# A change to a kernel

A Trainium2 kernel in Tile. Each change is traced through the code before it is run; then its result is given, and at the end why.

## The inputs

From the reference program:

~~~python
D_MODEL = 1024
BATCH = 1
SEQ = 256
DEPTH = 2
HEAD_DIM = 64
BLOCK = 128
WINDOW = 128
A_Q_HEADS = 8
A_KV_HEADS = 2
A_GROUP = A_Q_HEADS // A_KV_HEADS
B_HEADS = 4
B_V_DIM = 2 * HEAD_DIM
D_FF = 2816
RMS_EPS = 1e-6
NEG_INF = -1e30
A_Q_COLS = A_Q_HEADS * HEAD_DIM
A_KV_COLS = A_KV_HEADS * HEAD_DIM
B_QK_COLS = B_HEADS * 2 * HEAD_DIM
B_V_COLS = B_HEADS * B_V_DIM
IN_COLS = A_Q_COLS + 2 * A_KV_COLS + 2 * B_QK_COLS + B_V_COLS
MIX_WIDTH = A_Q_COLS + B_V_COLS
SPLITS = list(np.cumsum([A_Q_COLS, A_KV_COLS, A_KV_COLS, B_QK_COLS, B_QK_COLS]))
kernel_name = "hybrid_swa_sink_diffattn_alibi_macaron"
_drawn_inputs = setup_inputs
def setup_inputs(seed: int = 0) -> dict:
    key = jax.random.key(seed)
    ks = jax.random.split(key, 24)
    f32 = jnp.float32
    def nrm(k, shape, scale):
        return jax.random.normal(k, shape, f32) * scale
    def gain(k, shape):
        return 1.0 + 0.02 * jax.random.normal(k, shape, f32)
    return {
        "x": jax.random.normal(ks[0], (BATCH, SEQ, D_MODEL), f32),
        "ffn1_norm": gain(ks[1], (DEPTH, D_MODEL)),
        "ffn1_w_gate": nrm(ks[2], (DEPTH, D_MODEL, D_FF), D_MODEL ** -0.5),
        "ffn1_w_up": nrm(ks[3], (DEPTH, D_MODEL, D_FF), D_MODEL ** -0.5),
        "ffn1_w_down": nrm(ks[4], (DEPTH, D_FF, D_MODEL), D_FF ** -0.5),
        "mix_norm": gain(ks[5], (DEPTH, D_MODEL)),
        "w_in": nrm(ks[6], (DEPTH, D_MODEL, IN_COLS), D_MODEL ** -0.5),
        "sink": nrm(ks[7], (DEPTH, A_Q_HEADS), 0.5),
        "lam_q1": nrm(ks[8], (DEPTH, HEAD_DIM), 0.1),
        "lam_k1": nrm(ks[9], (DEPTH, HEAD_DIM), 0.1),
        "lam_q2": nrm(ks[10], (DEPTH, HEAD_DIM), 0.1),
        "lam_k2": nrm(ks[11], (DEPTH, HEAD_DIM), 0.1),
        "diff_subln": gain(ks[12], (DEPTH, B_V_DIM)),
        "w_out": nrm(ks[13], (DEPTH, MIX_WIDTH, D_MODEL), MIX_WIDTH ** -0.5),
        "ffn2_norm": gain(ks[14], (DEPTH, D_MODEL)),
        "ffn2_w_gate": nrm(ks[15], (DEPTH, D_MODEL, D_FF), D_MODEL ** -0.5),
        "ffn2_w_up": nrm(ks[16], (DEPTH, D_MODEL, D_FF), D_MODEL ** -0.5),
        "ffn2_w_down": nrm(ks[17], (DEPTH, D_FF, D_MODEL), D_FF ** -0.5),
        "final_norm": gain(ks[18], (D_MODEL,)),
    }
def setup_inputs(seed=0):
    import zlib
    import numpy as np
    out = dict(_drawn_inputs(seed))
    spreads = {}
    factors = {'ffn1_norm': 4.012,
     'sink': 47.0,
     'lam_q1': 2.725,
     'diff_subln': 18.475,
     'ffn2_norm': 5.64,
     'final_norm': 8.422,
     'lam_k2': 4.095}
    for name, (base, spread) in spreads.items():
        noise = np.random.default_rng([zlib.crc32(name.encode()), seed]).standard_normal(out[name].shape)
        drawn = base * np.exp(spread * noise) if base else spread * noise
        out[name] = __import__('jax').numpy.asarray(drawn.astype(out[name].dtype))
    for name, factor in factors.items():
        out[name] = (out[name] * factor).astype(out[name].dtype)
    return out
~~~

## The kernel

This version passes the check below. Lines that stand in the diff are not repeated here, as marked.

~~~python
import math
from contextlib import ExitStack
import concourse.bass as bass
import concourse.tile as tile
from concourse import mybir
from concourse.masks import make_identity
from concourse._compat import with_exitstack
F32 = mybir.dt.float32
F32R = mybir.dt.float32r
AF = mybir.ActivationFunctionType
ALU = mybir.AluOpType
P = 128
D = 1024
S = 256
DEPTH = 2
FF = 2816
KC = D // P
FC = FF // P
HB = 4
EPS = 1e-6
QA, KA, VA, QB, KB, VB = 0, 512, 640, 768, 1280, 1792
BIG = 1e33
# ... lines 23 to 28 stand in the diff
    nc = tc.nc
    pe, act, dve, pool, sp = nc.tensor, nc.scalar, nc.vector, nc.gpsimd, nc.sync
    const = ctx.enter_context(tc.tile_pool(name="const", bufs=1))
# ... lines 32 to 44 stand in the diff
        return tp.tile(list(shape), dt, tag=tag, bufs=bufs, name=nm_(tag))
    f = lambda t: t.bitcast(F32)
# ... lines 47 to 52 stand in the diff
    def plain(w, c0, n, k0=0, kn=None):
        src = rows(w, c0, n, k0, kn)
        kn = src.shape[1]
        return (kn, n, lambda t: [(t, src)])
    def emit_load(i):
        kn, n, moves = specs[i]
# ... lines 59 to 73 stand in the diff
            else:
                views = [(raw.rearrange("p k (s c d) -> p c k s d", s=2, c=2)[:, c, a:b],
                          hi.rearrange("p k (c s d) -> p c k s d", s=2, c=2)[:, c, a:b],
# ... lines 77 to 90 stand in the diff
        def ffn_specs(wg, wu, wd, last):
            for b in range(FC // 2):
                specs.append(plain(wg[l], b * 256, 256))
                specs.append(plain(wu[l], b * 256, 256))
            if not last:
                for j in range(4):
                    for k0 in (0, 8, 16):
                        specs.append(plain(wd[l], j * 256, 256, k0, min(8, FC - k0)))
            else:
                for j in range(2):
                    for k0 in range(0, FC, 4):
# ... lines 102 to 119 stand in the diff
                return [
                    (t[0:64, 0:4], wo[0:256, c].rearrange("(k p) n -> p k n", p=64)),
                    (t[64:128, 0:4], wo[256:512, c].rearrange("(k p) n -> p k n", p=64)),
                    (t[:, 4:8], wo[512:1024, c].rearrange("(k p) n -> p k n", p=P)),
# ... lines 124 to 148 stand in the diff
    pool.iota(dist_i, pattern=[[P, 2], [-1, S]], base=0, channel_multiplier=1)
    distB = const.tile([P, 2, S], F32, name="distB")
    distA = const.tile([P, 2, S], F32, name="distA")
    dflat = distB.rearrange("p a b -> p (a b)")
    aflat = distA.rearrange("p a b -> p (a b)")
    dve.tensor_copy(aflat, dist_i)
    dve.scalar_tensor_tensor(dflat, in0=aflat, scalar=-1.0, in1=aflat, op0=ALU.mult, op1=ALU.max)
    dve.tensor_scalar(aflat, dflat, 128.5, BIG, op0=ALU.is_gt, op1=ALU.mult)
    dve.tensor_tensor(aflat, aflat, dflat, op=ALU.add)
    qscA = const.tile([P, 4], F32, name="qscA")
    qscB = const.tile([P, 4], F32, name="qscB")
    slopeA = [2.0 ** -(h + 1) for h in range(8)]
    slopeB = [2.0 ** -(2 * (h + 1)) for h in range(4)]
    for c in range(4):
        pool.memset(qscA[0:64, c:c + 1], -0.125 / slopeA[c])
        pool.memset(qscA[64:128, c:c + 1], -0.125 / slopeA[c + 4])
        pool.memset(qscB[:, c:c + 1], -0.125 / slopeB[c])
    snk = const.tile([P, DEPTH, 4, 2, 2], F32, name="snk")
    snk_in = const.tile([P, DEPTH * 8], F32, name="snk_in")
    pool.dma_start(snk_in, sink.rearrange("l h -> (l h)").partition_broadcast(P))
    sv = snk_in.rearrange("p (l s c) -> p l c s", l=DEPTH, s=2)
    for t in range(2):
        for l in range(DEPTH):
            pool.tensor_copy(snk[:, l, :, t, :], sv[:, l])
    nsnk = const.tile([P, DEPTH, 4, 2, 2], F32, name="nsnk")
    pool.tensor_scalar(nsnk.rearrange("p a b c d -> p (a b c d)"), snk.rearrange("p a b c d -> p (a b c d)"),
                       -1.0, 0.0, op0=ALU.mult, op1=ALU.add)
    lam_init = [0.8 - 0.6 * math.exp(-0.3 * l) for l in range(DEPTH)]
    lin = const.tile([P, 4, DEPTH * 64], F32, name="lin")
    for i, a in enumerate((lq1, lk1, lq2, lk2)):
        pool.dma_start(lin[:, i], a.rearrange("l d -> (l d)").partition_broadcast(P))
    lsum = const.tile([P, 2, DEPTH], F32, name="lsum")
    lpr = const.tile([P, 2, DEPTH * 64], F32, name="lpr")
    nlam = const.tile([P, DEPTH], F32, name="nlam")
    gsub = const.tile([P, DEPTH], F32, name="gsub")
    def make_lam():
        for i in range(2):
            pool.tensor_tensor(lpr[:, i], lin[:, 2 * i], lin[:, 2 * i + 1], op=ALU.mult)
        dve.tensor_reduce(lsum.rearrange("p a b -> p (a b)"),
                          lpr.rearrange("p a (l d) -> p (a l) d", l=DEPTH), axis=mybir.AxisListType.X, op=ALU.add)
        lex = const.tile([P, 2, DEPTH], F32, name="lex")
        act.activation(lex, lsum, AF.Exp)
        dve.tensor_tensor(nlam, lex[:, 1], lex[:, 0], op=ALU.subtract)
        for l in range(DEPTH):
            dve.tensor_scalar_add(nlam[:, l:l + 1], nlam[:, l:l + 1], -lam_init[l])
            dve.tensor_scalar_mul(gsub[:, l:l + 1], gcol[:, 48 + l:49 + l], 1.0 - lam_init[l])
    xt = const.tile([P, KC, S], F32, name="xt")
    def wide(acc, w, j, xs, kcs, first, last):
        hi, lo = w
        for i, (wk, xk) in enumerate(kcs):
            wh = hi[:, wk, j * P:(j + 1) * P]
            wl = lo[:, wk, j * P:(j + 1) * P]
            xv = xs[xk // 2][:, xk % 2]
            pe.matmul(acc, lhsT=wh, rhs=xv, start=first and i == 0, stop=False)
            pe.matmul(acc[:, 0:S], lhsT=wl, rhs=xv[:, 0:S], start=False, stop=last and i == len(kcs) - 1)
    def both(sl, n=2):
        c = tmp()
        t = tmp()
        act.copy(c[:, :n], sl[:, :n, S:512])
        dve.tensor_tensor(t[:, :n], sl[:, :n, 0:S], c[:, :n], op=ALU.add)
        return t
    def split(dst, src, scale=None):
        act.copy(dst[:, :, 0:S], src)
        dve.tensor_tensor(dst[:, :, S:512], src, f(dst[:, :, 0:S]), op=ALU.subtract)
    def bc(r, n=2):
        return r.unsqueeze(1).to_broadcast([P, n, S])
    class Norm:
        def __init__(self, g0):
            self.g0, self.xs = g0, []
            self.acc = tmp("acc", 2, (P, S))
        def pair(self, j):
            xs = blk()
            for i in range(2):
                g = gcol[:, self.g0 + 2 * j + i:self.g0 + 2 * j + i + 1]
                act.activation(xs[:, i, 0:S], xt[:, 2 * j + i], AF.Identity, scale=g)
                dve.scalar_tensor_tensor(xs[:, i, S:512], in0=xt[:, 2 * j + i], scalar=g, in1=f(xs[:, i, 0:S]),
                                         op0=ALU.mult, op1=ALU.subtract)
# ... lines 226 to 238 stand in the diff
            dve.tensor_scalar(ms, sl[:, 0, 0:2], 1.0 / D, EPS, op0=ALU.mult, op1=ALU.add)
            self.r = tmp("r", 2, (P, 2))
            pool.tensor_tensor(self.r, ms, mhalf[:, 0:2], op=ALU.pow)
            dg = tmp("dg", 1, (P, S))
            for t in range(2):
                dve.tensor_scalar_mul(dg[:, t * P:(t + 1) * P], ident, self.r[:, t:t + 1])
            pe.matmul(sl[:, 1, 0:S], lhsT=ones, rhs=dg, start=True, stop=True)
            self.R = tmp("R", 2, (P, S))
            act.copy(self.R, sl[:, 1, 0:S])
            self.hR = tmp("hR", 2, (P, S))
            act.mul(self.hR, sl[:, 1, 0:S], 0.5)
# ... lines 250 to 272 stand in the diff
        def finish(gs, us):
            g = both(gs)
            dve.tensor_tensor(g, g, bc(norm.R), op=ALU.mult)
            act.activation(g, g, AF.Silu)
            u = both(us)
            dve.tensor_tensor(u, u, g, op=ALU.mult)
            h = blk()
            split(h, u)
            hT.append(h)
        for b in range(FC // 2):
            if b == 0:
                wg = weights()
                wu = weights()
                gs, us = first_groups(norm, (wg, wu))
            else:
                gs = group(norm, weights())
                us = group(norm, weights())
            finish(gs, us)
# ... lines 291 to 347 stand in the diff
                    c = slice(a * 256, a * 256 + 256)
                    dve.tensor_tensor_reduce(out=e[:, t, c], in0=sl[:, t, c], in1=dist[:, t], scale=slopes[a],
# ... lines 350 to 419 stand in the diff
            for hh in range(2):
                for t in range(2):
                    for kc in range(2):
                        pe.transpose(tsl[:, kc, hh * 256 + t * P:hh * 256 + (t + 1) * P],
                                     a_b[2 * hp + hh][:, t, kc * P:(kc + 1) * P], ident)
            aT = blk(F32)
            act.copy(aT[:, 0], tsl[:, 0])
            dve.tensor_copy(aT[:, 1], tsl[:, 1])
            for hh in range(2):
                h = 2 * hp + hh
# ... lines 430 to 448 stand in the diff
            for a in range(2):
                for t in range(2):
                    for kc in range(2):
                        pe.transpose(tsl[:, kc, a * 256 + t * P:a * 256 + (t + 1) * P],
                                     p_a[c][:, t, a * 256 + kc * P:a * 256 + (kc + 1) * P], ident)
# ... lines 454 to 468 stand in the diff
                pe.transpose(tsl[:, h // 2, (h % 2) * 256 + t * P:(h % 2) * 256 + (t + 1) * P],
                             on[:, t, h * P:(h + 1) * P], ident)
        for hp in range(2):
            src = tsl[:, hp].rearrange("p (a n) -> p a n", a=2)
            dst = oT[2 + hp]
            act.activation(dst[:, :, 0:S], src, AF.Copy, scale=gsub[:, l:l + 1])
            dve.scalar_tensor_tensor(dst[:, :, S:512], in0=src, scalar=gsub[:, l:l + 1], in1=f(dst[:, :, 0:S]),
# ... lines 476 to 484 stand in the diff
        for w, s in ((w0, s0), (w1, s1)):
            for i in range(2):
                wide(s[:, i], w, i, oT, ka, True, False)
        for j, w, s in ((0, w0, s0), (1, w1, s1)):
            for i in range(2):
# ... lines 490 to 519 stand in the diff
        sl = slot()
        for c in range(KC):
            pe.transpose(sl[:, c // 4, (c % 4) * P:(c % 4 + 1) * P], xt[:, c, t * P:(t + 1) * P], ident)
        act.copy(xk[t][:, 0], sl[:, 0])
        dve.tensor_copy(xk[t][:, 1], sl[:, 1])
    gf = blk(F32)
    sp.dma_start(gf.rearrange("p a n -> p (a n)"), nf.partition_broadcast(P))
    ss = tmp("fss", 1, (P, 2, 2))
    for j in range(2):
        sl = slot()
        for k0 in range(0, FC, 4):
            hi, lo = weights()
            n = min(4, FC - k0)
            order = [(k, t) for k in range(n) for t in range(2)] if k0 + 4 < FC else [(k, t) for t in range(2) for k in range(n)]
            for k, t in order:
                kk = k0 + k
                hv = hT[kk // 2][:, kk % 2]
                hh, hl = hv[:, t * P:(t + 1) * P], hv[:, S + t * P:S + (t + 1) * P]
                pe.matmul(sl[:, t], lhsT=hh, rhs=hi[:, k], start=kk == 0, stop=False)
                pe.matmul(sl[:, t], lhsT=hl, rhs=hi[:, k], start=False, stop=False)
                pe.matmul(sl[:, t], lhsT=hh, rhs=lo[:, k], start=False, stop=kk == FC - 1)
        for t in range(2):
            dve.scalar_tensor_tensor(xk[t][:, j], in0=sl[:, t], scalar=norm2.hr[:, t:t + 1], in1=xk[t][:, j],
                                     op0=ALU.mult, op1=ALU.add)
            jk = tmp("tmp", 5)
            act.activation(jk.rearrange("p a n -> p (a n)"), xk[t][:, j], AF.Square, accum_out=ss[:, t, j:j + 1])
    rf = tmp("rf", 1, (P, 2))
    for t in range(2):
        dve.tensor_tensor(rf[:, t:t + 1], ss[:, t, 0:1], ss[:, t, 1:2], op=ALU.add)
        dve.tensor_scalar(rf[:, t:t + 1], rf[:, t:t + 1], 1.0 / D, EPS, op0=ALU.mult, op1=ALU.add)
        pool.tensor_tensor(rf[:, t:t + 1], rf[:, t:t + 1], mhalf[:, 0:1], op=ALU.pow)
        ob = blk(F32)
        for j in range(2):
            dve.scalar_tensor_tensor(ob[:, j], in0=xk[t][:, j], scalar=rf[:, t:t + 1], in1=gf[:, j],
                                     op0=ALU.mult, op1=ALU.mult)
            sp.dma_start(out[0, t * P:(t + 1) * P, j * 512:(j + 1) * 512], ob[:, j])
_INS = ["x", "ffn1_norm", "ffn1_w_gate", "ffn1_w_up", "ffn1_w_down", "mix_norm", "w_in", "sink",
        "lam_q1", "lam_k1", "lam_q2", "lam_k2", "diff_subln", "w_out",
        "ffn2_norm", "ffn2_w_gate", "ffn2_w_up", "ffn2_w_down", "final_norm"]
_OUTS = [((1, S, D), "float32")]
def kernel(**inputs):
    import numpy as _np
    import concourse.bacc as _bacc
    import concourse.tile as _tile
    from concourse import mybir as _mybir
    from concourse.bass_utils import run_bass_kernel_spmd as _run
    nc = _bacc.Bacc("TRN2", target_bir_lowering=False, num_devices=1)
    arrays, args = {}, []
    for name in _INS:
        a = _np.ascontiguousarray(inputs[name])
        arrays[f"in_{name}_dram"] = a
        args.append(nc.dram_tensor(f"in_{name}_dram", a.shape, _mybir.dt.from_np(a.dtype), kind="ExternalInput").ap())
    for i, (shape, dtype) in enumerate(_OUTS):
        dt = _mybir.dt.from_np(_np.dtype(dtype))
        args.append(nc.dram_tensor(f"out_{i}_dram", shape, dt, kind="ExternalOutput").ap())
    with _tile.TileContext(nc) as tc:
        trunk(tc, *args)
    r = _run(nc, [arrays], core_ids=[0])
    got = tuple(r.results[0][f"out_{i}_dram"] for i in range(len(_OUTS)))
    return got[0]
~~~

## The check

Each version is built for the chip and then run in the instruction-level simulator with its race detector on. The run must end, and the outputs must be finite and agree with the reference within bounds. A version can fail by a data race, a semaphore race, a deadlock, NaN or inf, wrong values, a read of memory that it has not written, or a refusal by the build. The simulator fills memory that was never written with NaN and refuses most reads of bytes that still belong to an earlier tile. Tile gives a tile its slot at its first write; tiles of one tag take their slots in the order in which the code first writes them, while other ready work may be reordered; a deadlock over slots is found when the kernel is built. The race detector takes semaphore waits and drains, with what follows from them, as order. Queue order serves between TensorE's matmuls and transposes, except in the row-tile case below; on another engine it does not order a compute instruction's write after an earlier compute instruction's read, whatever the distance. It also counts as data races, when nothing orders them, two engines on one PSUM bank and 32-partition quadrant, reads included; two matmuls from different row tiles of one tiling mode into one bank and quadrant; and two Pool instructions in which different Q7 cores both read or both write the same 16 partitions, the cores being counted from each operand's start partition. A wait on an engine's compute instruction covers its earlier compute instructions. Most reads of SBUF or PSUM bytes last written under another tensor's name are refused, padding included.

## Change 1, to the kernel above

~~~diff
--- before.py
+++ after.py
@@ -23,6 +23,7 @@
 LOOK = 2
 N_RAW, N_HI, N_LO = 3, 3, 3
 N_S4 = 18
+N_PS = 3
 @with_exitstack
 def trunk(ctx: ExitStack, tc: tile.TileContext, x, n1, g1, u1, d1, nm, w_in, sink,
           lq1, lk1, lq2, lk2, subln, w_out, n2, g2, u2, d2, nf, out):
@@ -32,13 +33,15 @@
     wp = ctx.enter_context(tc.tile_pool(name="wp", bufs=1))
     s4 = ctx.enter_context(tc.tile_pool(name="s4", bufs=N_S4))
     tp = ctx.enter_context(tc.tile_pool(name="tp", bufs=1))
-    ps = ctx.enter_context(tc.tile_pool(name="ps", bufs=4, space=bass.MemoryType.PSUM))
+    ps = ctx.enter_context(tc.tile_pool(name="ps", bufs=1, space=bass.MemoryType.PSUM))
     uid = [0]
     def nm_(s):
         uid[0] += 1
         return f"{s}_{uid[0]}"
     def slot():
-        return ps.tile([P, 2, 512], F32, tag="ps", name=nm_("ps"))
+        return ps.tile([P, 2, 512], F32, tag="ps", bufs=N_PS, name=nm_("ps"))
+    def bank():
+        return ps.tile([P, 2, S], F32, tag="pb", bufs=8 - 2 * N_PS, name=nm_("pb"))
     def blk(dt=F32R):
         return s4.tile([P, 2, 512], dt, tag="s4", name=nm_("s4"))
     def tmp(tag="tmp", bufs=5, shape=(P, 2, 256), dt=F32):
@@ -47,6 +50,7 @@
     specs = []
     loaded = {}
     paired = set()
+    pooled = set()
     def rows(w, c0, n, k0=0, kn=None):
         kn = (w.shape[0] // P if kn is None else kn)
         return w[k0 * P:(k0 + kn) * P, c0:c0 + n].rearrange("(k p) n -> p k n", p=P)
@@ -59,15 +63,14 @@
         raw = wp.tile([P, kn, n], F32, tag="raw", bufs=N_RAW, name=nm_("raw"))
         hi = wp.tile([P, kn, n], F32R, tag="whi", bufs=N_HI, name=nm_("whi"))
         lo = wp.tile([P, kn, n], F32R, tag="wlo", bufs=N_LO, name=nm_("wlo"))
-        cuts = [0, kn // 2, kn]
-        if i == 0:
-            cuts = [0, 2, 4, 8]
-            for a, b in zip(cuts, cuts[1:]):
-                for dst, src in moves(raw[:, a:b]):
-                    sp.dma_start(dst, src[:, a:b])
-        else:
-            for dst, src in moves(raw):
+        cuts = [0, kn // 2, kn] if i > 1 else [0, 2, 4, 6, 8]
+        for dst, src in moves(raw):
+            if i > 1:
                 sp.dma_start(dst, src)
+            else:
+                for a, b in zip(cuts, cuts[1:]):
+                    sp.dma_start(dst[:, a:b], src[:, a:b])
+                    yield
         for a, b in zip(cuts, cuts[1:]):
             if i not in paired:
                 views = [(raw[:, a:b], hi[:, a:b], lo[:, a:b])]
@@ -77,14 +80,18 @@
                           lo.rearrange("p k (c s d) -> p c k s d", s=2, c=2)[:, c, a:b]) for c in range(2)]
             for r_, h_, l_ in views:
                 act.copy(h_, r_)
-                dve.tensor_tensor(l_, r_, f(h_), op=ALU.subtract)
+                eng = pool if i in pooled and a > 0 else dve
+                eng.tensor_tensor(l_, r_, f(h_), op=ALU.subtract)
+            if i < 2:
+                yield
         loaded[i] = (hi, lo)
     nxt = [0, 0]
     def weights():
         i = nxt[0]
         nxt[0] += 1
         while nxt[1] <= min(i + LOOK, len(specs) - 1):
-            emit_load(nxt[1])
+            for _ in emit_load(nxt[1]):
+                pass
             nxt[1] += 1
         return loaded.pop(i)
     for l in range(DEPTH):
@@ -102,18 +109,17 @@
                         specs.append(plain(wd[l], j * 512, 512, k0, min(4, FC - k0)))
         ffn_specs(g1, u1, d1, False)
         wi = w_in[l]
-        for c0 in (KB, KB + 256, QB, QB + 256):
+        mixed = len(specs)
+        for c0 in (KB, KB + 256, QB, QB + 256, KA):
             specs.append(plain(wi, c0, 256))
         for c in range(2):
             def qa_moves(t, c=c, wi=wi):
                 return [(t[:, :, h * P:(h + 1) * P], rows(wi, QA + h * 256 + c * P, P)) for h in range(2)]
             paired.add(len(specs))
             specs.append((KC, 256, qa_moves))
-        specs.append(plain(wi, KA, 128))
-        for k0, kn in ((0, 3), (3, 3), (6, 2)):
-            def v_moves(t, k0=k0, kn=kn, wi=wi):
-                return [(t[:, :, 0:P], rows(wi, VA, P, k0, kn)), (t[:, :, P:640], rows(wi, VB, 512, k0, kn))]
-            specs.append((kn, 640, v_moves))
+        for k0 in (0, 4):
+            specs.append(plain(wi, VB, 512, k0, 4))
+        pooled.update(range(mixed, len(specs)))
         for j in range(4):
             def o_moves(t, j=j, wo=w_out[l]):
                 c = slice(j * 256, (j + 1) * 256)
@@ -124,25 +130,27 @@
                 ]
             specs.append((8, 256, o_moves))
         ffn_specs(g2, u2, d2, l == DEPTH - 1)
+    NG = 6 * KC + 2
+    grow = const.tile([NG, P], F32, name="grow")
+    for i, g in enumerate((n1, nm, n2)):
+        act.dma_start(grow[i * 16:(i + 1) * 16], g.rearrange("l (k p) -> (l k) p", p=P))
+    act.dma_start(grow[48:50], subln)
     xin = [blk(F32) for _ in range(2)]
-    for h in range(2):
-        for t in range(2):
-            sp.dma_start(xin[t][:, h], x[0, t * P:(t + 1) * P, h * 512:(h + 1) * 512])
-    emit_load(0)
-    nxt[1] = 1
+    xin = [xin[j // 2][:, j % 2].rearrange("p (t d) -> p t d", t=2) for j in range(4)]
+    early = [emit_load(0), emit_load(1)]
+    for j in range(4):
+        sp.dma_start(xin[j], x[0].rearrange("(t p) d -> p t d", p=P)[:, :, j * 256:(j + 1) * 256])
+        for e in early:
+            next(e)
+    nxt[1] = 2
     ident = const.tile([P, P], F32, name="ident")
     make_identity(nc, ident)
     ones = const.tile([P, P], F32, name="ones")
     pool.memset(ones, 1.0)
     mhalf = const.tile([P, 8], F32, name="mhalf")
     pool.memset(mhalf, -0.5)
-    NG = 6 * KC + 2
-    grow = const.tile([NG, P], F32, name="grow")
-    for i, g in enumerate((n1, nm, n2)):
-        pool.dma_start(grow[i * 16:(i + 1) * 16], g.rearrange("l (k p) -> (l k) p", p=P))
-    pool.dma_start(grow[48:50], subln)
     gcol = const.tile([P, NG], F32, name="gcol")
-    gsl = slot()
+    gsl = bank()
     pe.transpose(gsl[:, 0, 0:NG], grow, ident[:NG, :NG])
     dve.tensor_copy(gcol, gsl[:, 0, 0:NG])
     dist_i = const.tile([P, 512], mybir.dt.int32, name="dist_i")
@@ -226,13 +234,14 @@
             self.xs.append(xs)
             sq = tmp("sq", 2)
             act.activation(sq, xt[:, 2 * j:2 * j + 2], AF.Square)
+            eng = dve if j == 3 else pool
             if j == 0:
-                pool.tensor_tensor(self.acc, sq[:, 0], sq[:, 1], op=ALU.add)
+                eng.tensor_tensor(self.acc, sq[:, 0], sq[:, 1], op=ALU.add)
             else:
-                pool.tensor_tensor(self.acc, self.acc, sq[:, 0], op=ALU.add)
-                pool.tensor_tensor(self.acc, self.acc, sq[:, 1], op=ALU.add)
+                eng.tensor_tensor(sq[:, 0], sq[:, 0], sq[:, 1], op=ALU.add)
+                eng.tensor_tensor(self.acc, self.acc, sq[:, 0], op=ALU.add)
         def stats(self):
-            sl = slot()
+            sl = bank()
             for t in range(2):
                 pe.matmul(sl[:, 0, t:t + 1], lhsT=self.acc[:, t * P:(t + 1) * P], rhs=ones[:, 0:1], start=True, stop=True)
             ms = tmp("ms", 2, (P, 2))
@@ -250,23 +259,33 @@
             self.hr = tmp("hr", 2, (P, 2))
             dve.tensor_scalar_mul(self.hr, self.r, 0.5)
     KALL = [(k, k) for k in range(KC)]
-    def first_groups(norm, ws, tail=6):
-        sls = []
-        for w in ws:
-            sl = slot()
-            for j in range(2):
-                wide(sl[:, j], w, j, norm.xs, KALL[:tail], True, False)
-            sls.append(sl)
-        norm.xs_last()
+    def narrow(acc, w, j, xs, kcs, first, last):
+        hi, lo = w
+        for i, (wk, xk) in enumerate(kcs):
+            wh = hi[:, wk, j * P:(j + 1) * P]
+            wl = lo[:, wk, j * P:(j + 1) * P]
+            xv = xs[xk // 2][:, xk % 2]
+            pe.matmul(acc, lhsT=wh, rhs=xv[:, 0:S], start=first and i == 0, stop=False)
+            pe.matmul(acc, lhsT=wh, rhs=xv[:, S:512], start=False, stop=False)
+            pe.matmul(acc, lhsT=wl, rhs=xv[:, 0:S], start=False, stop=last and i == len(kcs) - 1)
+    def first_groups(norm, ws, new=None, mm=None):
+        new, mm = new or slot, mm or wide
+        sls = [new() for _ in ws]
+        for k in range(0, KC, 2):
+            for w, sl in zip(ws, sls):
+                for j in range(2):
+                    mm(sl[:, j], w, j, norm.xs, KALL[k:k + 2], k == 0, k == KC - 2)
         norm.stats()
-        for w, sl in zip(ws, sls):
-            for j in range(2):
-                wide(sl[:, j], w, j, norm.xs, KALL[tail:], False, True)
         return sls
-    def group(norm, w, n=2):
+    def group(norm, w):
         sl = slot()
-        for j in range(n):
+        for j in range(2):
             wide(sl[:, j], w, j, norm.xs, KALL, True, True)
+        return sl
+    def ngroup(norm, w):
+        sl = bank()
+        for j in range(2):
+            narrow(sl[:, j], w, j, norm.xs, KALL, True, True)
         return sl
     def ffn_up(norm):
         hT = []
@@ -291,57 +310,57 @@
         return hT
     def ffn_down(norm, hT, nxt_norm):
         for j in range(4):
-            sl = slot()
+            sl = slot() if j < 3 else bank()
             for k0 in (0, 8, 16):
                 w = weights()
                 n = min(8, FC - k0)
                 for i in range(2):
-                    wide(sl[:, i], w, i, hT, [(k, k0 + k) for k in range(n)], k0 == 0, k0 == 16)
-            t = both(sl)
-            dve.tensor_tensor(t, t, bc(norm.hR), op=ALU.mult)
+                    (wide if j < 3 else narrow)(sl[:, i], w, i, hT, [(k, k0 + k) for k in range(n)], k0 == 0, k0 == 16)
+            if j < 3:
+                t = both(sl)
+                dve.tensor_tensor(t, t, bc(norm.hR), op=ALU.mult)
+            else:
+                t = tmp()
+                dve.tensor_tensor(t, sl, bc(norm.hR), op=ALU.mult)
             xj = xt[:, 2 * j:2 * j + 2]
             dve.tensor_tensor(xj, xj, t, op=ALU.add)
-            nxt_norm.take(j)
-    class Lazy(Norm):
-        def take(self, j):
-            self.pair(j)
-        def xs_last(self):
-            pass
+            nxt_norm.pair(j)
     def mix(l, norm, nxt_norm):
         kbs = {}
-        def kblock():
-            out_ = blk()
-            pool.memset(f(out_)[0:64, :, 256:512], 0.0)
-            pool.memset(f(out_)[64:128, :, 0:256], 0.0)
-            return out_
-        def k_finish(sl, n, names):
-            t = both(sl, n)
-            dve.tensor_tensor(t[:, :n], t[:, :n], bc(norm.R, n), op=ALU.mult)
+        den_b = tmp("den_b", 1, (P, HB, 4))
+        def k_finish(t, n, names):
+            kh, kl = blk(), blk()
+            for kt in (kh, kl):
+                pool.memset(f(kt)[0:64, :n, 256:512], 0.0)
+                pool.memset(f(kt)[64:128, :n, 0:256], 0.0)
+            for a in range(2):
+                pp = slice(a * 64, a * 64 + 64)
+                cc = slice(a * 256, a * 256 + 256)
+                act.copy(kh[pp, :n, cc], t[pp, :n])
+                dve.tensor_tensor(kl[pp, :n, cc], t[pp, :n], f(kh[pp, :n, cc]), op=ALU.subtract)
             for i in range(n):
-                kb = kblock()
-                for a in range(2):
-                    pp = slice(a * 64, a * 64 + 64)
-                    cc = slice(a * 256, a * 256 + 256)
-                    act.copy(kb[pp, 0, cc], t[pp, i])
-                    dve.tensor_tensor(kb[pp, 1, cc], t[pp, i], f(kb[pp, 0, cc]), op=ALU.subtract)
-                kbs[names[i]] = kb
+                kbs[names[i]] = (kh[:, i], kl[:, i])
+        def rmul(sl):
+            t = tmp()
+            dve.tensor_tensor(t, sl, bc(norm.R), op=ALU.mult)
+            return t
         def q_finish(sl, sc):
-            t = both(sl)
+            t = tmp()
             q = tp.tile([P, 2, 512], F32R, tag="q", bufs=3, name=nm_("q"))
             for i in range(2):
-                dve.scalar_tensor_tensor(t[:, i], in0=t[:, i], scalar=sc[i], in1=norm.R, op0=ALU.mult, op1=ALU.mult)
+                dve.scalar_tensor_tensor(t[:, i], in0=sl[:, i], scalar=sc[i], in1=norm.R, op0=ALU.mult, op1=ALU.mult)
             split(q, t)
             return [q[:, 0], q[:, 1]]
-        def scores(q, kb, dist, slopes, init):
+        def scores(q, kb, dist, slopes, init, den):
+            kh, kl = kb
             sl = slot()
             for t in range(2):
                 qh, ql = q[:, t * P:(t + 1) * P], q[:, S + t * P:S + (t + 1) * P]
-                pe.matmul(sl[:, t], lhsT=qh, rhs=kb[:, 0], start=True, stop=False)
-                pe.matmul(sl[:, t], lhsT=ql, rhs=kb[:, 0], start=False, stop=False)
-                pe.matmul(sl[:, t], lhsT=qh, rhs=kb[:, 1], start=False, stop=True)
+                pe.matmul(sl[:, t], lhsT=qh, rhs=kh, start=True, stop=False)
+                pe.matmul(sl[:, t], lhsT=ql, rhs=kh, start=False, stop=False)
+                pe.matmul(sl[:, t], lhsT=qh, rhs=kl, start=False, stop=True)
             e = blk(F32)
             negm = tmp("negm", 4, (P, 4))
-            den = tmp("den", 4, (P, 4))
             for t in range(2):
                 for a in range(2):
                     n = 2 * t + a
@@ -350,70 +369,65 @@
                                              scalar=init[n], op0=ALU.add, op1=ALU.min, accum_out=negm[:, n:n + 1])
                     act.activation(e[:, t, c], e[:, t, c], AF.Exp, scale=-1.0, bias=negm[:, n:n + 1],
                                    accum_out=den[:, n:n + 1])
-            return e, den, negm
+            return e, negm
         def soft_b(h, q):
-            e, den, _ = scores(q, kbs["b", h], distB, [slopeB[h]] * 2, [3e38] * 4)
-            r = tmp("rc", 4, (P, 4))
-            dve.reciprocal(r, den)
-            for t in range(2):
-                dve.tensor_scalar(e[:, t, 256:512], e[:, t, 256:512], r[:, 2 * t + 1:2 * t + 2], nlam[:, l:l + 1],
-                                  op0=ALU.mult, op1=ALU.mult)
-                dve.scalar_tensor_tensor(e[:, t, 0:256], in0=e[:, t, 0:256], scalar=r[:, 2 * t:2 * t + 1],
-                                         in1=e[:, t, 256:512], op0=ALU.mult, op1=ALU.add)
+            den = den_b[:, h]
+            e, _ = scores(q, kbs["b", h], distB, [slopeB[h]] * 2, [3e38] * 4, den)
+            d2 = den.rearrange("p (t a) -> p a t", a=2)
+            r = tmp("rc", 4, (P, 2))
+            dve.reciprocal(r, d2[:, 1])
+            dve.scalar_tensor_tensor(r, in0=r, scalar=nlam[:, l:l + 1], in1=d2[:, 0], op0=ALU.mult, op1=ALU.mult)
+            for t in range(2):
+                dve.scalar_tensor_tensor(e[:, t, 0:256], in0=e[:, t, 256:512], scalar=r[:, t:t + 1],
+                                         in1=e[:, t, 0:256], op0=ALU.mult, op1=ALU.add)
             return e
         def soft_a(c, q):
             ns = nsnk[:, l, c].rearrange("p t s -> p (t s)")
-            e, den, negm = scores(q, kbs["a"], distA, [slopeA[c], slopeA[c + 4]], [ns[:, n:n + 1] for n in range(4)])
+            den = tmp("den", 4, (P, 4))
+            e, negm = scores(q, kbs["a"], distA, [slopeA[c], slopeA[c + 4]], [ns[:, n:n + 1] for n in range(4)], den)
             es = tmp("es", 4, (P, 4))
             dve.tensor_tensor(es, negm, snk[:, l, c].rearrange("p t s -> p (t s)"), op=ALU.add)
             act.activation(es, es, AF.Exp)
             dve.tensor_tensor(den, den, es, op=ALU.add)
-            r = tmp("rc", 4, (P, 4))
-            dve.reciprocal(r, den)
+            dve.reciprocal(den, den)
             for t in range(2):
                 for a in range(2):
                     cc = slice(a * 256, a * 256 + 256)
-                    dve.tensor_scalar_mul(e[:, t, cc], e[:, t, cc], r[:, 2 * t + a:2 * t + a + 1])
+                    dve.tensor_scalar_mul(e[:, t, cc], e[:, t, cc], den[:, 2 * t + a:2 * t + a + 1])
             return e
-        wk0, wk1 = weights(), weights()
-        s0, s1 = first_groups(norm, (wk0, wk1))
-        k_finish(s0, 2, [("b", 0), ("b", 1)])
-        k_finish(s1, 2, [("b", 2), ("b", 3)])
-        q0 = q_finish(group(norm, weights()), [qscB[:, 0:1], qscB[:, 1:2]])
-        sB1 = group(norm, weights())
+        s0, s1 = first_groups(norm, (weights(), weights()), bank, narrow)
+        k_finish(rmul(s0), 2, [("b", 0), ("b", 1)])
+        k_finish(rmul(s1), 2, [("b", 2), ("b", 3)])
+        q0 = q_finish(ngroup(norm, weights()), [qscB[:, 0:1], qscB[:, 1:2]])
+        q1 = q_finish(ngroup(norm, weights()), [qscB[:, 2:3], qscB[:, 3:4]])
         a_b = [soft_b(0, q0[0]), soft_b(1, q0[1])]
-        q1 = q_finish(sB1, [qscB[:, 2:3], qscB[:, 3:4]])
-        sA0 = group(norm, weights())
+        tkv = rmul(ngroup(norm, weights()))
+        k_finish(tkv, 1, ["a"])
+        vsl = bank()
+        vA = tmp("vA", 1, (P, 2, P))
+        for kc in range(2):
+            pe.transpose(vsl[:, kc, 0:P], tkv[:, 1, kc * P:(kc + 1) * P], ident)
+        act.copy(vA, vsl[:, :, 0:P])
         a_b += [soft_b(2, q1[0]), soft_b(3, q1[1])]
-        qA0 = q_finish(sA0, [qscA[:, 0:1], qscA[:, 1:2]])
-        sA1 = group(norm, weights())
-        wka = weights()
-        slk = slot()
-        wide(slk[:, 0], wka, 0, norm.xs, KALL, True, True)
-        k_finish(slk, 1, ["a"])
-        qA1 = q_finish(sA1, [qscA[:, 2:3], qscA[:, 3:4]])
-        vsl = [slot(), slot()]
-        v = [tp.tile([P, 640], F32, tag="v", bufs=2, name=nm_("v")) for _ in range(2)]
-        p_a = []
-        for k0, kn in ((0, 3), (3, 3), (6, 2)):
+        qA0 = q_finish(ngroup(norm, weights()), [qscA[:, 0:1], qscA[:, 1:2]])
+        qA1 = q_finish(ngroup(norm, weights()), [qscA[:, 2:3], qscA[:, 3:4]])
+        p_a = [soft_a(0, qA0[0]), soft_a(1, qA0[1])]
+        vsl = slot()
+        vB = tp.tile([P, 2, 512], F32, tag="v", bufs=1, name=nm_("v"))
+        for k0 in (0, 4):
             hi, lo = weights()
-            for k in range(kn):
+            for k in range(4):
                 kk = k0 + k
                 xv = norm.xs[kk // 2][:, kk % 2]
                 for t in range(2):
                     xh, xl = xv[:, t * P:(t + 1) * P], xv[:, S + t * P:S + (t + 1) * P]
-                    for c in range(2):
-                        o = vsl[t][:, c, 0:320]
-                        cc = slice(c * 320, c * 320 + 320)
-                        pe.matmul(o, lhsT=xh, rhs=hi[:, k, cc], start=kk == 0, stop=False)
-                        pe.matmul(o, lhsT=xl, rhs=hi[:, k, cc], start=False, stop=False)
-                        pe.matmul(o, lhsT=xh, rhs=lo[:, k, cc], start=False, stop=kk == KC - 1)
+                    pe.matmul(vsl[:, t], lhsT=xh, rhs=hi[:, k], start=kk == 0, stop=False)
+                    pe.matmul(vsl[:, t], lhsT=xl, rhs=hi[:, k], start=False, stop=False)
+                    pe.matmul(vsl[:, t], lhsT=xh, rhs=lo[:, k], start=False, stop=kk == KC - 1)
             if k0 == 0:
-                p_a += [soft_a(0, qA0[0]), soft_a(1, qA0[1])]
-            if k0 == 3:
                 p_a += [soft_a(2, qA1[0]), soft_a(3, qA1[1])]
         for t in range(2):
-            act.activation(v[t].rearrange("p (c n) -> p c n", c=2), vsl[t][:, :, 0:320], AF.Copy, scale=norm.r[:, t:t + 1])
+            act.activation(vB[:, t], vsl[:, t], AF.Copy, scale=norm.r[:, t:t + 1])
         osl = slot()
         for hp in range(2):
             tsl = slot()
@@ -430,19 +444,22 @@
                 for t in range(2):
                     for kc in range(2):
                         pe.matmul(osl[:, t, h * P:(h + 1) * P], lhsT=aT[:, kc, hh * 256 + t * P:hh * 256 + (t + 1) * P],
-                                  rhs=v[kc][:, P + h * P:P + (h + 1) * P], start=kc == 0, stop=kc == 1)
-        ss = tmp("ss", 1, (P, 8))
-        for t in range(2):
-            for h in range(HB):
+                                  rhs=vB[:, kc, h * P:(h + 1) * P], start=kc == 0, stop=kc == 1)
+        ss = tmp("ss", 1, (P, 2, HB))
+        for h in range(HB):
+            for t in range(2):
                 j_ = tmp("junk", 2, (P, P))
-                act.activation(j_, osl[:, t, h * P:(h + 1) * P], AF.Square, accum_out=ss[:, t * HB + h:t * HB + h + 1])
-        dve.tensor_scalar(ss, ss, 1.0 / P, EPS, op0=ALU.mult, op1=ALU.add)
-        rb = tmp("rb", 1, (P, 8))
-        pool.tensor_tensor(rb, ss, mhalf, op=ALU.pow)
+                act.activation(j_, osl[:, t, h * P:(h + 1) * P], AF.Square, accum_out=ss[:, t, h:h + 1])
+        d1 = den_b.rearrange("p h (t a) -> p a t h", a=2)[:, 0]
+        dd = tmp("dd", 1, (P, 2, HB))
+        dve.scalar_tensor_tensor(dd, in0=d1, scalar=EPS, in1=d1, op0=ALU.mult, op1=ALU.mult)
+        dve.scalar_tensor_tensor(ss, in0=ss, scalar=1.0 / P, in1=dd, op0=ALU.mult, op1=ALU.add)
+        rb = tmp("rb", 1, (P, 2, HB))
+        pool.tensor_tensor(rb.rearrange("p t h -> p (t h)"), ss.rearrange("p t h -> p (t h)"), mhalf, op=ALU.pow)
         on = blk(F32)
         for t in range(2):
             dve.tensor_tensor(on[:, t].rearrange("p (h d) -> p h d", h=HB), osl[:, t].rearrange("p (h d) -> p h d", h=HB),
-                              rb[:, t * HB:(t + 1) * HB].unsqueeze(2).to_broadcast([P, HB, P]), op=ALU.mult)
+                              rb[:, t].unsqueeze(2).to_broadcast([P, HB, P]), op=ALU.mult)
         oT = [blk() for _ in range(4)]
         for c in range(4):
             tsl = slot()
@@ -454,15 +471,15 @@
             pT = blk(F32)
             act.copy(pT[:, 0], tsl[:, 0])
             dve.tensor_copy(pT[:, 1], tsl[:, 1])
-            sl = slot()
+            sl = bank().rearrange("p a n -> p (a n)")
             for kc in range(2):
-                pe.matmul(sl[:, 0], lhsT=v[kc][:, 0:P], rhs=pT[:, kc], start=kc == 0, stop=kc == 1)
+                pe.matmul(sl, lhsT=vA[:, kc], rhs=pT[:, kc], start=kc == 0, stop=kc == 1)
             o = oT[c // 2][:, c % 2]
             for a in range(2):
                 pp = slice(a * 64, a * 64 + 64)
                 cc = slice(a * 256, a * 256 + 256)
-                act.copy(o[pp, 0:S], sl[pp, 0, cc])
-                dve.tensor_tensor(o[pp, S:512], sl[pp, 0, cc], f(o[pp, 0:S]), op=ALU.subtract)
+                act.copy(o[pp, 0:S], sl[pp, cc])
+                dve.tensor_tensor(o[pp, S:512], sl[pp, cc], f(o[pp, 0:S]), op=ALU.subtract)
         tsl = slot()
         for h in range(HB):
             for t in range(2):
@@ -476,9 +493,10 @@
                                      op0=ALU.mult, op1=ALU.subtract)
         def out_finish(j, sl):
             xj = xt[:, 2 * j:2 * j + 2]
-            dve.tensor_tensor(xj, xj, sl[:, :, S:512], op=ALU.add)
+            if j < 3:
+                dve.tensor_tensor(xj, xj, sl[:, :, S:512], op=ALU.add)
             dve.tensor_tensor(xj, xj, sl[:, :, 0:S], op=ALU.add)
-            nxt_norm.take(j)
+            nxt_norm.pair(j)
         ka, kb_ = KALL[:4], KALL[4:]
         w0, w1 = weights(), weights()
         s0, s1 = slot(), slot()
@@ -490,30 +508,34 @@
                 wide(s[:, i], w, i, oT, kb_, False, True)
             out_finish(j, s)
         for j in (2, 3):
-            w, s = weights(), slot()
+            w, s = weights(), slot() if j < 3 else bank()
             for i in range(2):
-                wide(s[:, i], w, i, oT, KALL, True, True)
+                (wide if j < 3 else narrow)(s[:, i], w, i, oT, KALL, True, True)
             out_finish(j, s)
-    norm = Lazy(0)
+    norm = Norm(0)
     for j in range(4):
-        sl = slot()
+        sl = bank()
         for i in range(2):
             for t in range(2):
-                c = 2 * j + i
-                pe.transpose(sl[:, i, t * P:(t + 1) * P], xin[t][:, c // 4, (c % 4) * P:(c % 4 + 1) * P], ident)
-        act.copy(xt[:, 2 * j:2 * j + 2], sl[:, :, 0:S])
+                pe.transpose(sl[:, i, t * P:(t + 1) * P], xin[j][:, t, i * P:(i + 1) * P], ident)
+        act.copy(xt[:, 2 * j:2 * j + 2], sl)
         norm.pair(j)
+        for e in early:
+            next(e)
+    for e in early:
+        for _ in e:
+            pass
     for l in range(DEPTH):
         hT = ffn_up(norm)
-        norm_m = Lazy(16 + l * 8)
+        norm_m = Norm(16 + l * 8)
         ffn_down(norm, hT, norm_m)
         if l == 0:
             make_lam()
-        norm2 = Lazy(32 + l * 8)
+        norm2 = Norm(32 + l * 8)
         mix(l, norm_m, norm2)
         hT = ffn_up(norm2)
         if l < DEPTH - 1:
-            norm = Lazy((l + 1) * 8)
+            norm = Norm((l + 1) * 8)
             ffn_down(norm2, hT, norm)
     xk = [blk(F32) for _ in range(2)]
     for t in range(2):
~~~

### Trace

1. The diff in order, without judgement.
- PSUM: tag "ps" drops from 4 to `N_PS` = 3 two-bank slots; new tag "pb" holds `[P, 2, S]` F32 tiles with `bufs=8 - 2 * N_PS`.
- `emit_load` becomes a generator; loads 0 and 1 come in four pieces; for indices in `pooled`, some `lo` subtractions go to Pool.
- Specs: KA becomes a 256-column block (K and V of A) ahead of the paired QA blocks; V of B is two `[4, 512]` loads.
- Setup: `grow` loads on the ACT queue; `xin` is re-cut by columns; `gsl` becomes a bank.
- `Norm.pair`: partial sums on Pool or DVE; `stats` takes a bank instead of a slot.
- `narrow` and `ngroup` are new; `first_groups` interleaves by k and by j, and calls `norm.stats()` last.
- `ffn_down`: j = 3 uses a bank and `narrow`.
- `mix`: merged K tiles, unnormalised B softmax, `vA`, `vB`, `den_b`, `dd`, banks for q, k and A's v.
- Output projection: j = 3 on a bank. Opening: the transposes of x on banks.

2. Space in PSUM. A "ps" tile is 2*512*4 = 4096 bytes, two banks; three take six. A "pb" tile is 2*256*4 = 2048 bytes, one bank; `8 - 2 * 3` = 2 of them. The sum is 8 banks, exactly what the Trainium skill's PSUM page gives per partition. It fits, and "pb" has two slots.

3. Loader generators. For i = 0, `cuts` is [0,2,4,6,8] and `plain` gives one move, so four yields follow the DMAs. The setup loop calls `next` four times and issues all four. Each pass of the opening j loop resumes one cast; after the fourth cast the generator sits at its last yield, and the final drain reaches `loaded[i] = (hi, lo)`. `nxt[1] = 2` makes the first `weights()` emit load 2 only. Three slots per tag suffice.

4. Spec order against consumption in `mix`. Emitted: KB, KB+256, QB, QB+256, KA, QA pair 0, QA pair 1, VB 0, VB 4. Consumed: two in `first_groups`, two for q0 and q1, one for `tkv`, two for qA0 and qA1, two in the `k0` loop. They match. Columns 512 to 767 are K then V of A, so `tkv[:, 0]` is K and `tkv[:, 1]` is V.

5. Is the unnormalised B softmax still right? `r` = nlam * den0/den1, so e becomes den0 times the old result, per token. `ss/P + EPS*den0²` is den0² * (ms + EPS), and `rb` divides den0 out again. `d1` indexes (t a) with a = 0, agreeing with `n = 2 * t + a`. The algebra holds.

6. Who holds the two "pb" slots in `mix`? The call is `first_groups(norm, (weights(), weights()), bank, narrow)`. Inside, `sls = [new() for _ in ws]` makes two bank tiles, s0 and s1. At k = 0 the loop runs w0 j = 0, w0 j = 1, w1 j = 0, w1 j = 1; the first `narrow` of each writes its tile first. Both slots are taken from that point, once their previous owners are free.

After k = 0, 2, 4, 6, `norm.stats()` runs `sl = bank()`. Its first write is `pe.matmul(sl[:, 0, t:t + 1], ...)`, the third "pb" tile in code order. It needs s0 released.

7. Can s0 be released before `stats` writes? s0's reader is `rmul(s0)`: `dve.tensor_tensor(t, sl, bc(norm.R), op=ALU.mult)`. `norm.R` is written by `act.copy(self.R, sl[:, 1, 0:S])` inside `stats`, from the very tile that waits. So the `stats` tile waits for s0's release, the release waits for `rmul`, `rmul` waits for `norm.R`, and `norm.R` waits for the `stats` tile. s1 is no way out, because `rmul(s1)` reads the same `norm.R`.

8. Could another schedule escape? If the `stats` tile were given a slot before s1, its chain could finish. Yet tiles of one tag are first written in the order of the code, and s0 and s1 are both written at k = 0, ahead of `stats`. No reordering of other ready work changes that. `self.R` is an "R" tile from SBUF and gives no other source. The cycle stands on every schedule, in layer 0's `mix`.

9. Does the cycle also arise earlier? `ffn_up` calls `first_groups(norm, (wg, wu))` with `new` defaulting to `slot`: two of three "ps" slots, while `stats` takes a free "pb" slot. The opening transposes hold a "pb" tile only until `act.copy(xt[...], sl)`. `ffn_down` at j = 3 holds one bank, read with `norm.hR`, which has long been written. These pass.

10. A further question: accumulation groups sharing a bank. `sl[:, 0]` and `sl[:, 1]` of a bank tile now lie in one 2 KiB bank. In `first_groups` with `narrow`, j = 0 starts at k = 0 and sums k 0 and 1; then j = 1 issues `start=True`. The Trainium skill's PSUM page says the first-matmul flag clears the written bits over the whole bank in the quadrants written. At k = 2, the first matmul onto `sl[:, 0]` has `start=False`, finds clear bits and overwrites, losing the terms of k 0 and 1.

`ffn_down` at j = 3 does likewise: both i groups start at `k0 == 0`, so at k0 = 8 the i = 0 half is overwritten and the first eight chunks vanish. On the chip nothing raises an error; the values would be wrong.

11. Other groups on banks. `ngroup` finishes j = 0 before j = 1 starts. The output projection's j = 3 does the same, with KALL in one call. The x transposes into one bank accumulate nothing. `stats` completes its two column matmuls singly before `sl[:, 1]`. None of these loses a sum.

12. Remaining places, briefly. Pool's new operands `r_`, `f(h_)` and `l_` are in SBUF, as are `sq` and `acc`, so Pool meets no PSUM. `vA` is written by `act.copy` before the A output matmuls; `vB` by both `act.activation` calls before use. `k_finish(tkv, 1, ["a"])` writes and reads index 0 only, both halves covered by memset and copy.

13. Weighing. Two faults stand: the slot cycle in `mix`, and the cleared written bits in step 10. The first is certain and stops the build, so the wrong sums would never be computed. The forecast is a deadlock over the "pb" slots, found when the kernel is built.

Verdict before the run: it deadlocks (chance of passing: 2 in 100).

### Result

The version deadlocked.

~~~text
DeadlockException: Deadlock detected!
Tile pb_239_1977 (needed by I-1978, InstMatmult from kernel.py::246) is waiting for a slot of tag 'pb' of pool 'ps' (bufs=2); all of that tag's slots are held by pb_237_1879, pb_238_1880.
Tile whi_259_2082 (needed by I-2086, InstTensorCopy from kernel.py::82) is waiting for a slot of tag 'whi' of pool 'wp' (bufs=3); all of that tag's slots are held by whi_232_1864, whi_235_1872, whi_253_2019.
Tile raw_295_2379 (needed by I-2382, InstDMACopy from kernel.py::69) is waiting for a slot of tag 'raw' of pool 'wp' (bufs=3); all of that tag's slots are held by raw_258_2081, raw_272_2193, raw_289_2316.
If the tiles on a line above must be live at the same time, raise bufs= for their tag or give some of them another tag.
  line 597, in kernel: with _tile.TileContext(nc) as tc:
~~~

## Trying a fix

Steps 6 to 8 found this: pb_237_1879 and pb_238_1880 are s0 and s1, holding both 'pb' slots (bufs=2), and pb_239_1977 is the tile of `stats`. The 'whi' and 'raw' lines follow from it. Step 10's overwritten sums are mended too, in `first_groups` and `ffn_down`.

~~~diff
--- before.py
+++ after.py
@@ -311,5 +311,5 @@
     def ffn_down(norm, hT, nxt_norm):
         for j in range(4):
-            sl = slot() if j < 3 else bank()
+            sl = slot() if j < 3 else slot()[:, :, 0:S]
             for k0 in (0, 8, 16):
                 w = weights()
@@ -396,5 +396,5 @@
                     dve.tensor_scalar_mul(e[:, t, cc], e[:, t, cc], den[:, 2 * t + a:2 * t + a + 1])
             return e
-        s0, s1 = first_groups(norm, (weights(), weights()), bank, narrow)
+        s0, s1 = first_groups(norm, (weights(), weights()), lambda: slot()[:, :, 0:S], narrow)
         k_finish(rmul(s0), 2, [("b", 0), ("b", 1)])
         k_finish(rmul(s1), 2, [("b", 2), ("b", 3)])
~~~

s0 and s1 now take two of three "ps" slots, so `stats` gets a "pb" bank and `norm.R` can be written. Each half of these tiles, and of the j = 3 tile in `ffn_down`, starts its own bank, so no start flag clears the other's bits. The views keep the 256-column shapes. PSUM stays at 8 banks. The remaining risk is a fault hidden so far, such as a Pool subtraction into F32R or a race in the rewritten `mix`. Chance of passing: 80 in 100.

The patched version passed the check.

The run confirms that the build finds an order and that the outputs agree; the patched version was not run on a chip. The patch cures the fault. It gives up the change's single banks for s0, s1 and the j = 3 tile of `ffn_down`, which each occupy two banks again. The two hunks ran together, so neither is proven alone. A "ps" slot for the `stats` tile in `mix` would also break the cycle, but not restore the sums.

## Why change 1 failed

The rule that decides the build is that tiles of one tag are first written in code order, as stated with the check, and that a slot is free only after its tile's last access, here the read in `rmul`. A later tile that feeds the readers of all the tag's holders can then never be written. Before the change `stats` took one of four "ps" slots while the groups held two, so the cycle could not close.

The sums rest on the PSUM page's rule in step 10. Before the change each half of a slot tile had a bank to itself, so interleaved groups could not clear each other's written bits.

On a chip. The build stops while the instructions are being ordered, so no program exists and nothing reaches a chip.

The trace in hindsight. Steps 6 to 8 decided the result, and the builder found no schedule that escapes. The second fault, step 10's cleared bits, never ran, since the build stopped first. By the rule on the PSUM skill page it stands in the failing code, in `first_groups` with `narrow` and in `ffn_down` at j = 3. The patched version gives each half its own bank in both places, and its outputs agreed with the reference.

To carry over. When tiles move to a new tag with fewer slots, count the tiles of that tag live at once, and check whether a later tile of the tag produces a value that the earlier tiles' readers need before they can release. When two halves come to share a bank, check also that their accumulation groups are not interleaved with a start flag each.
